# A change to a kernel

A Trainium2 kernel in raw Bass. Each change is traced through the code before it is run; then its result is given, and at the end why.

## The inputs

From the reference program:

~~~python
D_MODEL = 1024
BATCH = 1
SEQ = 256
DEPTH = 1
RET_HEADS = 8
RET_DK = 64
RET_DV = 128
RET_CHUNK = 128
ROPE_BASE = 10000.0
SB_HEADS = 8
SB_DH = 64
SB_BLOCK = 128
PEER_HEADS = 8
N_KEYS = 128
N_EXPERTS = N_KEYS * N_KEYS
PEER_TOPK = 16
PEER_DKEY = 256
PEER_CHUNK = 128
EPS = 1e-6
RET_QK = RET_HEADS * RET_DK
RET_V = RET_HEADS * RET_DV
SB_W = SB_HEADS * SB_DH
IN_SIZES = (RET_QK, RET_QK, RET_V, RET_V, SB_W, SB_W, SB_W, D_MODEL, D_MODEL)
IN_WIDTH = sum(IN_SIZES)
DEPTH_2 = 2
CHUNK = 64
N_MIXERS = 2
N_A_LAYERS = (DEPTH_2 + 1) // 2
N_B_LAYERS = DEPTH_2 // 2
SGU_CHUNK = 2 * CHUNK
SGU_HALF = D_MODEL
SGU_GROUPS = 16
SGU_GROUP_DIM = SGU_HALF // SGU_GROUPS
RWKV_HEAD_DIM = 64
RWKV_HEADS = D_MODEL // RWKV_HEAD_DIM
DECAY_LORA = 64
AAA_LORA = 64
GATE_LORA = 160
GN_EPS = 64e-5
N_SHIFT_MIX = 6
FFN_DIM = 2816
CONV_WIDTH = 3
RMS_EPS = 1e-6
_drawn_inputs = setup_inputs
def setup_inputs(seed=0):
    out = dict(first_inputs(seed))
    for name, value in second_inputs(seed + 1).items():
        if name != "x":
            out[name + "_2"] = value
    return out
def setup_inputs(seed=0):
    import zlib
    import numpy as np
    out = dict(_drawn_inputs(seed))
    spreads = {}
    factors = {'ret_k_norm': 2.995,
     'ret_group_norm': 2.78,
     'sb_q_norm': 3.978,
     'sb_k_norm': 4.257,
     'sgu_b_in_2': 3.666,
     'sgu_g_v_2': 5.213,
     'rwkv_w1_2': 8.0,
     'rwkv_w2_2': 8.0,
     'rwkv_a0_2': 3.331,
     'rwkv_a1_2': 8.0,
     'rwkv_a2_2': 8.0,
     'rwkv_k_k_2': 3.266,
     'rwkv_ln_w_2': 3.01,
     'rwkv_ln_b_2': 7.784,
     'ffn_conv_b_2': 3.216}
    for name, (base, spread) in spreads.items():
        noise = np.random.default_rng([zlib.crc32(name.encode()), seed]).standard_normal(out[name].shape)
        drawn = base * np.exp(spread * noise) if base else spread * noise
        out[name] = __import__('jax').numpy.asarray(drawn.astype(out[name].dtype))
    for name, factor in factors.items():
        out[name] = (out[name] * factor).astype(out[name].dtype)
    return out
~~~

## The kernel

This version passes the check below. Parts that the changes do not touch are left out, as marked.

~~~python
import numpy as np
import concourse.bass as bass
from concourse import mybir
P = 128
D = 1024
KT = D // P
SEQ = 256
TC = SEQ // P
HEADS = 8
DK = 64
DV = 128
N_KEYS = 128
# ... lines 13 to 16 left out
RCH = 64
NRC = SEQ // RCH
PAIRS = 8
EPS = 1e-6
# ... lines 21 to 29 left out
AX = mybir.AxisListType.X
RQ, RK, RV, SQ, SK, SV, RG, GA, GB = 0, 512, 1024, 2048, 2560, 3072, 3584, 4608, 5632
PROJ_W = 6656
CONST_PARTS = [("ident", 128), ("ones", 128), ("iota", 128), ("decay", HEADS * 256), ("cos", 64), ("sin", 64), ("stick_neg", 128),
               ("from_on", 128), ("up_to", 128), ("su", 128), ("iu", 128), ("su16", 128), ("sl16", 128), ("eu", 128), ("head_ones", 128)]
CONST_AT = {}
# ... lines 36 to 44 left out
PARAM_AT = {}
# ... lines 46 to 50 left out
UNIT_W = 2048
RAW_SLOTS = 5
HI_SLOTS = 3
UNIT_PARTS = [("WIN", 26), ("BRET", 4), ("BSB", 2), ("WOUT", 4), ("WQ", 8), ("SV", 4), ("SU", 4), ("WS", 1), ("SOUT", 4),
              ("LORA1", 1), ("K", 4), ("LORA2", 1), ("R", 4), ("GATE1", 1), ("V", 4), ("GATE2", 1), ("WO", 4)]
UNIT_AT = {}
_at = 0
for _n, _w in UNIT_PARTS:
    UNIT_AT[_n] = _at
# ... lines 60 to 62 left out
SPLIT_UNITS = [n for n in range(N_UNITS) if n not in WHOLE_UNITS]
HOST_ORDER = ("WIN", "BRET", "BSB", "WOUT", "WQ", "SV", "SU", "WS", "SOUT", "R", "K", "LORA1", "LORA2", "V", "GATE1", "GATE2", "WO")
IN_RING = {}
# ... lines 66 to 68 left out
SLOT_OF = [n % RAW_SLOTS if n < UNIT_AT["LORA1"] else (n - UNIT_AT["LORA1"]) % RAW_SLOTS for n in range(N_UNITS)]
BEFORE = [max([m for m in range(n) if SLOT_OF[m] == SLOT_OF[n]], default=None) for n in range(N_UNITS)]
N_WIN = 13
ROWS_RING = 8
class BankPlan:
# ... lines 74 to 76 left out
        self.at = {}
        self.next = 0
        self.held = set()
    def hold(self, names):
        self.held = {self.at[n][0] for n in names}
# ... lines 82 to 87 left out
        self.at[name] = (b, self.uses[b], self.fills[b])
        self.uses[b] += 1
        return self.at[name]
class Steps:
    def __init__(self, eng, sem):
        self.eng, self.sem, self.n = eng, sem, 0
    def mark(self, ins):
        ins.then_inc(self.sem, 1)
        self.n += 1
    def sync(self):
        self.eng.wait_ge(self.sem, self.n)
# ... lines 99 to 101 left out
def build(nc, d_x, d_const, d_param, d_rows, d_ring, d_k12, d_u, d_v, d_up, d_down, d_brow, d_final, d_out, upto=99):
    plan = BankPlan()
    sems = {}
    def S(name):
        if name not in sems:
            sems[name] = nc.alloc_semaphore(name)
        return sems[name]
    base = (nc.sbuf_base + 31) // 32 * 32
    total = (nc.sbuf_base + nc.sbuf_bytes_remaining - base) // 4
    def view(name, at, shape, dt=F32):
        return nc.alloc_sbuf_tensor_at(name, [P] + list(shape), dt, offset=base + 4 * at)
    at = 0
# ... lines 114 to 125 left out
    X = keep("X", [TC, D])
    XN = keep("XN", [TC, D])
    XN_AT = at - TC * D
# ... lines 129 to 131 left out
    qk_gain = keep("qk_gain", [4, DK])
    stat = keep("stat", [512])
    EXTRA_AT = at
    at += 1536
    RING_AT = at
# ... lines 137 to 142 left out
    ARENA_AT = RING_AT + (RAW_SLOTS + HI_SLOTS) * UNIT_W
    BROW_W = 3072
    BROW_AT = total - BROW_W
    ARENA_W = BROW_AT - ARENA_AT
    DECAY_AT = CONST_AT["decay"][0]
    def C(name):
        a, w = CONST_AT[name]
        return const[:, a:a + w]
    def col(name, j, n=1):
# ... lines 152 to 157 stand in the diff
    proj = view("proj", ARENA_AT, [TC, PROJ_W])
    a = ARENA_AT + TC * PROJ_W
    qkT = view("qkT", a, [4, 4, SEQ])
    scr = view("scr", a, [TC, 1024])
    a += 4096
    tmp = view("tmp", a, [2, 1024])
    Z = view("Z", a, [4, 384])
    a += 2048
    PT = view("PT", EXTRA_AT, [2, 384])
    W = view("W", a, [4, 384])
    a += 1536
# ... lines 169 to 175 stand in the diff
    SP = view("SP", XN_AT, [4, 384])
    Y = proj[:, :, RQ:RQ + 1024]
    a = ARENA_AT
# ... lines 179 to 318 left out
    PS = [nc.alloc_psum_tensor(f"bank{b}", [P, 512], F32) for b in range(8)]
# ... lines 320 to 329 left out
    def wait_filled(eng, name):
        b, _, fills = plan.at[name]
        eng.wait_ge(filled[b], fills)
        return PS[b]
    def wait_drained(eng, name):
        b, k, _ = plan.at[name]
        eng.wait_ge(drained[b], k + 1)
    def drain(name, ins):
        ins.then_inc(drained[plan.at[name][0]], 1)
# ... lines 339 to 369 left out
    def bc(ap, shape):
        return ap.to_broadcast([P] + list(shape))
    with nc.Block() as block:
        @block.tensor
        def _(pe):
            mm = nc.tensor.matmul
            def fill(name, fills=1):
                b, k, _ = plan.take(name, fills)
                if k:
                    pe.wait_ge(drained[b], k)
                return PS[b]
            def full(name, ins):
                ins.then_inc(filled[plan.at[name][0]], 1)
# ... lines 383 to 385 left out
            def parts(n, kt):
                h = SPLIT_UNITS.index(n)
                hi, lo = (w[:, :].rearrange("p (k n) -> p k n", k=kt) for w in (hi_tile(h), unit_lo[SLOT_OF[n]]))
                return hi, lo, lambda: pe.wait_ge(S("unit_hi_ready"), h + 1), lambda: pe.wait_ge(S("unit_lo_ready"), h + 1)
# ... lines 390 to 392 left out
            def transposes_of_tokens(i, c):
                banks = [2 * c, 2 * c + 1] if i in split_by_token else range(4)
# ... lines 395 to 406 left out
            def rows_first(name, n, x_hi_, x_lo_, i, groups):
                outs = [fill((name, 0, c)) for c in range(TC)]
                at_ = lambda x, k, c: x[:, k, c * P:(c + 1) * P]
                for g, group in enumerate(groups):
                    units = [parts(n + half, 4) for half in group]
                    for c in range(TC):
                        if c and g == 0 and i:
                            transposes_of_tokens(i, c)
                        for half, (hi, _, wait_hi, _) in zip(group, units):
# ... lines 416 to 423 left out
                    for half, (_, lo, _, wait_lo) in zip(group, units):
                        wait_lo()
                        for c in range(TC):
                            for k in range(4):
                                t = mm(outs[c][:, :], at_(x_hi_, 4 * half + k, c), lo[:, k, :], start=False, stop=half == 1 and k == 3)
                            if half:
                                full((name, 0, c), t)
                        if half:
                            release_when_filled(n + half, (name, 0, TC - 1))
                        else:
# ... lines 434 to 440 stand in the diff
                    at_ = lambda x, k, c: x[:, 4 * half + k, c * P:(c + 1) * P]
                    wait_hi()
# ... lines 443 to 454 stand in the diff
                        for k in range(4):
                            if arrived and c == 0:
                                arrived(4 * half + k)
                            mm(outs[c][:, :], at_(x_hi_, k, c), hi[:, k, :], start=half == 0 and k == 0, stop=False)
                            mm(outs[c][:, :], at_(x_lo_, k, c), hi[:, k, :], start=False, stop=False)
                    wait_lo()
                    last_half = half == halves - 1
                    for c in range(TC):
                        for k in range(4):
                            t = mm(outs[c][:, :], at_(x_hi_, k, c), lo[:, k, :], start=False, stop=last_half and k == 3)
                        if last_half:
                            full((name, j, c), t)
                    if last_half:
                        release_when_filled(n + half, (name, j, TC - 1))
                    else:
# ... lines 470 to 475 stand in the diff
                wait_hi()
                for m in range(2):
                    w = slice(m * P, (m + 1) * P)
# ... lines 479 to 489 left out
            def first_cols(name, n, x_hi_, x_lo_, i):
                units = [parts(n + b, KT) for b in range(2)]
                outs = [fill((name, b)) for b in range(2)]
                tile = lambda w, k, m: w[:, k, m * P:(m + 1) * P]
                part = lambda b, m: outs[b][:, m * SEQ:(m + 1) * SEQ]
# ... lines 495 to 505 left out
                for b in range(2):
                    units[b][3]()
                    for m in range(2):
                        for k in range(KT):
                            t = mm(part(b, m), tile(units[b][1], k, m), x_hi_[:, k, :], start=False, stop=k == KT - 1, skip_group_check=True)
                    full((name, b), t)
                    release_when_filled(n + b, (name, b))
# ... lines 513 to 519 stand in the diff
                        m, c = 2 * g + j // 2, j % 2
                        at_ = (RQ, RK, SQ, SK)[s] + m * P
                        t = nc.tensor.transpose(o[:, j * P:(j + 1) * P], proj[:, c, at_:at_ + P], ident)
                    full(("qk", s, g), t)
# ... lines 524 to 533 left out
            def ret_values(h):
                wait_drained(pe, ("proj", 3, 1))
                v = [proj[:, c, RV + h * DV:RV + (h + 1) * DV] for c in range(TC)]
                o = fill(("ry", h))
                wait_drained(pe, ("rs", h))
# ... lines 539 to 551 left out
            def stick_values(half):
                wait_drained(pe, ("proj", 6, 1))
                pe.wait_ge(S("stick_w_ready"), half + 1)
                o = fill(("sb", half))
                for h in range(4):
                    r = slice(DK * (h % 2), DK * (h % 2) + DK)
                    at_ = (h // 2) * SEQ
                    v = [proj[:, c, SV + (4 * half + h) * DK:SV + (4 * half + h + 1) * DK] for c in range(TC)]
# ... lines 560 to 565 stand in the diff
                else:
                    rows("proj", UNIT_AT["WIN"] + 2 * j, j, x_hi, x_lo_attn)
                if upto < 2:
# ... lines 569 to 572 left out
                if j == 7:
                    heads_turned(2)
                    heads_turned(3)
# ... lines 576 to 581 stand in the diff
                if j == 8:
                    stick_scores(0)
                if j == 9:
                    pe.wait_ge(S("const_loaded"), 16)
                    stick_sums(0)
                if j == 10:
                    stick_values(0)
# ... lines 589 to 623 stand in the diff
            first_cols("pq", UNIT_AT["WQ"], x_hi, x_lo, 1)
            for b in range(2, 8):
                cols("pq", UNIT_AT["WQ"] + b, b, x_hi, x_lo)
# ... lines 627 to 639 left out
            def hidden(t, q, first):
# ... lines 641 to 644 left out
                hi, lo = (w.rearrange("p (k e) -> p k e", k=KT) for w in (rows_hi[q % 2][:, :], rows_lo[q][:, :]))
# ... lines 646 to 684 left out
            half_rows = lambda w, h: w[:, h * 512:(h + 1) * 512]
# ... lines 686 to 740 left out
            def cols_by_parts(name, n, b, x_hi_, x_lo_, hi_arrived, lo_arrived):
                hi, lo, wait_hi, wait_lo = parts(n, KT)
# ... lines 743 to 760 left out
            def feed_forward(l):
# ... lines 762 to 768 left out
                def first_up(n, s):
                    tile = lambda w, v, m, k: w[s][v][:, k, m * P:(m + 1) * P]
                    part = lambda v, m: PS[2 * s + v][:, m * SEQ:(m + 1) * SEQ]
# ... lines 772 to 852 left out
            def second_products(b):
                outs = [fill((name, b)) for name in ("w2", "a2")]
                for m in range(2):
                    at_ = (2 * b + m) * P
# ... lines 857 to 897 left out
            for b in range(4):
                o = fill(("g2", b))
                for m in range(2):
                    at_ = (2 * b + m) * P
# ... lines 902 to 1056 left out
            def turned(th):
                pe.wait_ge(S("ys_ready"), 2 * th + 2)
                for b in range(2):
                    o = fill(("yt", th, b), 2)
                    ends = [None, None]
                    for j in range(4):
                        for half in range(2):
                            for par in range(2):
                                r = head(par)
                                at_ = j * P + half * RCH
                                ends[par] = mm(o[r, at_:at_ + RCH], ys[r, 2 * th + half, 4 * b + j, :], ident[r, r], start=True, stop=True)
                    full_by_heads(("yt", th, b), ends)
            def out_rows(j, c):
                o = fill(("wo2", j, c))
                for half in range(2):
                    n = UNIT_AT["WO"] + 2 * j + half
                    hi, lo, wait_hi, wait_lo = parts(n, 4)
# ... lines 1074 to 1100 left out
        def _(sp):
            def load(n, free=False):
                if BEFORE[n] is not None and not free:
                    wait_released(sp, BEFORE[n])
                raw, src = unit_raw[SLOT_OF[n]], d_ring[IN_RING[n]]
# ... lines 1106 to 1193 left out
            if upto >= 7:
# ... lines 1195 to 1206 left out
                for c in range(NRC):
                    for par in range(2):
                        src = vtok[RCH * (c % 2):RCH * (c % 2) + RCH, c // 2, :].rearrange("p (m q v) -> p m q v", m=PAIRS, q=2)[:, :, par, :]
# ... lines 1210 to 1234 left out
        def _(act):
            A = nc.scalar.activation
            step = Steps(act, S("act_steps"))
            def norm_sums(i, before_last=None):
# ... lines 1239 to 1242 left out
                for n, (c, j) in enumerate(order):
# ... lines 1244 to 1247 left out
                    A(XN[:, c, w], X[:, c, w], ACT.Square, scale=1.0 / 32, accum_out=norm_ss(i, c, j)).then_inc(S("norm_ss"), 1)
                    if j:
                        act.wait_ge(S("norm_ss"), 4 * i + n + 1)
                        act.wait_ge(S("norm_ms"), 2 * i + c + 1)
                        A(norm_sd(i, c), norm_ss(i, c, 1), ACT.Sqrt, bias=norm_ss(i, c, 0)).then_inc(S("norm_sd"), 1)
            def hi_of(name, dst, gain=None):
                o = wait_filled(act, name)
                for m in range(2):
                    scale = 1.0 if gain is None else col(gain[0], gain[1] + m)
                    t = A(dst[:, m, :], o[:, m * SEQ:(m + 1) * SEQ], ACT.Copy, scale=scale)
                t.then_inc(S("turned_hi"), 1)
                hi_made[name] = len(hi_made) + 1
# ... lines 1260 to 1266 left out
            def units_ahead(last):
                while made[0] <= last:
                    n = made[0]
                    made[0] += 1
                    if n in WHOLE_UNITS:
                        continue
                    h = SPLIT_UNITS.index(n)
                    if h >= HI_SLOTS and h < len(SPLIT_UNITS) - 1:
                        wait_released(act, SPLIT_UNITS[h - HI_SLOTS])
                    wait_loaded(act, n)
                    A(hi_tile(h)[:, :], unit_raw[SLOT_OF[n]][:, :], ACT.Copy).then_inc(S("unit_hi_ready"), 1)
            def copy(name, dst):
                o = wait_filled(act, name)
                drain(name, A(dst, o[:, :], ACT.Copy))
            norm_sums(0)
            act.wait_ge(S("param_loaded"), 16)
            norm_split(0, "norm_attn", (0, 1))
# ... lines 1284 to 1311 stand in the diff
                    act.wait_ge(S("minus_abs_ready"), (j - 6) // 2)
                    step(A(SP[:, :, :], SP[:, :, :], ACT.Exp))
                    A(SP[:, :, :], SP[:, :, :], ACT.Ln, bias=C("ones")[:, 0:1]).then_inc(S("ln_ready"), 1)
# ... lines 1315 to 1330 stand in the diff
            units_ahead(UNIT_AT["WQ"] + 1)
            norm_sums(1)
            norm_split(1, "norm_ffn")
            units_ahead(UNIT_AT["WQ"] + 2)
# ... lines 1335 to 1341 left out
            def hidden_gelu(t, q):
                act.wait_ge(S("hidden_filled"), t + 1)
                A(table[:, t, :], PS[q % 4][:, 0:SEQ], ACT.Gelu_apprx_tanh).then_inc(S("hidden_used"), 1)
            def hidden_gelu_in_bank(t, q):
                act.wait_ge(S("hidden_filled"), t + 1)
                A(PS[q % 4][:, 0:SEQ], PS[q % 4][:, 0:SEQ], ACT.Gelu_apprx_tanh).then_inc(S("gelu_ready"), 1)
            def hidden_round(i, first=False):
                for q in range(ROWS_RING):
# ... lines 1350 to 1354 left out
                    A(rows_hi[q % 2][:, :], rows_raw[q][:, :], ACT.Copy).then_inc(S("u_hi_ready"), 1)
# ... lines 1356 to 1365 left out
            def half_round(i, in_bank=ROWS_RING):
                for q in range(ROWS_RING):
# ... lines 1368 to 1370 left out
                    A(rows_hi[q % 2][:, :], rows_raw[q][:, :], ACT.Copy).then_inc(S("u_hi_ready"), 1)
# ... lines 1372 to 1379 left out
            def output_round(i, first=False):
                for q in range(ROWS_RING):
# ... lines 1382 to 1385 left out
                    A(rows_hi[q % 2][:, :], rows_raw[q][:, :], ACT.Copy).then_inc(S("v_hi_ready"), 1)
# ... lines 1387 to 1389 left out
                    A(a_hi[q % 2][:, :], table[:, t, :], ACT.Copy).then_inc(S("a_hi_ready"), 1)
# ... lines 1391 to 1428 left out
            def feed_forward(l):
                base_ = FBLOCKS * l
                at_ = PARAM_AT[f"conv{l}"]
# ... lines 1432 to 1579 left out
            def bonus_sums(c):
                o = wait_filled(act, ("bo", c))
                drain(("bo", c), A(bonus[:, c, :], o[:, 0:PAIRS], ACT.Copy))
# ... lines 1583 to 1600 left out
            def rows_deviation(c):
                act.wait_ge(S("ys_ms"), c + 1)
                at_ = 128 + PAIRS * c
                A(stat[:, at_:at_ + PAIRS], stat[:, at_:at_ + PAIRS], ACT.Sqrt).then_inc(S("ys_sd"), 1)
# ... lines 1605 to 1614 left out
            def yg_hi_of(th):
                for b in range(2):
                    act.wait_ge(S("yg_ready"), 2 * th + b + 1)
                    o = PS[plan.at[("yt", th, b)][0]]
                    A(yg_hi[:, 4 * b:4 * b + 4, th * P:(th + 1) * P], o[:, :].rearrange("p (j t) -> p j t", j=4), ACT.Copy).then_inc(S("yg_hi_ready"), 1)
            yg_hi_of(0)
            wait_drained(act, ("y_", NRC - 1))
            A(ysq[:, NRC - 1, :, :], ys[:, NRC - 1, :, :], ACT.Square).then_inc(S("last_squared"), 1)
# ... lines 1623 to 1625 left out
                return
            feed_forward(1)
            norm_sums(6)
        @block.vector
# ... lines 1630 to 1635 stand in the diff
                    ve.wait_ge(S("norm_ss"), 4 * i + norm_order(i).index((c, 0)) + 1)
                    V.tensor_scalar(norm_ss(i, c, 0), norm_ss(i, c, 0), EPS, None, ALU.add).then_inc(S("norm_ms"), 1)
                def scaled(c):
                    ve.wait_ge(S("norm_sd"), 2 * i + c + 1)
                    step(V.reciprocal(norm_rs(i, c), norm_sd(i, c)))
# ... lines 1641 to 1664 left out
            def lo_of(name, dst, hi, gain=None):
                o = wait_filled(ve, name)
                ve.wait_ge(S("turned_hi"), hi_made[name])
                for m in range(2):
                    src = o[:, m * SEQ:(m + 1) * SEQ]
                    hi_m = hi[:, m, :].bitcast(F32)
                    if gain is None:
                        t = V.tensor_tensor(dst[:, m, :], src, hi_m, ALU.subtract)
                    else:
                        t = V.scalar_tensor_tensor(dst[:, m, :], src, col(gain[0], gain[1] + m), hi_m, ALU.mult, ALU.subtract)
                drain(name, t)
            def norm_split(i, gain, x_lo_):
                for b in range(4):
# ... lines 1678 to 1681 left out
                    drain(("xt", i, b), t)
            def copy(name, dst):
                o = wait_filled(ve, name)
                drain(name, V.tensor_copy(dst, o[:, :]))
            def add_rows(name):
                def add(c, j):
                    o = wait_filled(ve, (name, j, c))
                    x = X[:, c, j * 512:(j + 1) * 512]
                    drain((name, j, c), V.tensor_tensor(x, o[:, :], x, ALU.add))
                return add
            norm_rows(0)
            ve.wait_ge(S("param_loaded"), 16)
# ... lines 1694 to 1734 stand in the diff
            def decayed(h):
                o = wait_filled(ve, ("rs", h))
                if h >= 2:
                    wait_filled(ve, ("ry", h - 2))
                step.mark(V.tensor_tensor(PT[:, h % 2, 0:SEQ], o[:, 0:SEQ], decay[:, h, :], ALU.mult))
                drain(("rs", h), V.tensor_tensor(PT[:, h % 2, SEQ:384], o[:, SEQ:384], decay[:, h, 0:P], ALU.mult))
            def stick_logits(half):
                if half:
                    ve.wait_ge(S("stick_w_ready"), half)
                for h in range(4):
# ... lines 1745 to 1748 left out
                    drain(("zs", 4 * half + h), V.tensor_scalar(Z[:, h, P:2 * P], o[:, P:2 * P], DK ** -0.5, None, ALU.mult))
# ... lines 1750 to 1754 left out
            def stick_weights(half):
                for h in range(4):
                    o = wait_filled(ve, ("cum", 4 * half + h))
                    drain(("cum", 4 * half + h), V.tensor_tensor(Z[:, h, :], Z[:, h, :], o[:, 0:384], ALU.subtract))
                wait_drained(ve, ("cum", 4 * half + 3))
                V.tensor_copy(stat[:, 480:481], C("ones")[:, 0:1]).then_inc(S("stick_log_ready"), 1)
# ... lines 1761 to 1818 stand in the diff
            norm_split(1, "norm_ffn", x_lo)
            for b in range(0, 8, 2):
                copy(("pq", b), qT[:, 2 * b:2 * b + 2, :].rearrange("p m t -> p (m t)"))
            index_bank = PS[7][:, 0:16 * TOPK].rearrange("p (m k) -> p m k", m=16)
            first_iota = PS[6][:, 0:TOPK]
# ... lines 1824 to 1840 left out
            for c in range(TC):
# ... lines 1842 to 1855 left out
                flat = lambda h: cand[:, c, h, :, :].rearrange("p a b -> p (a b)")
# ... lines 1857 to 1860 left out
                V.tensor_tensor(g4, best[:, c, :, :], bc(best[:, c, :, 0:1], [HEADS, TOPK]), ALU.subtract).then_inc(S("margin_ready"), 1)
# ... lines 1862 to 1875 left out
            for c in range(TC):
# ... lines 1877 to 1880 left out
                V.tensor_tensor(g4, g4, bc(stat[:, 464:472].unsqueeze(2), [HEADS, TOPK]), ALU.mult).then_inc(S("pick_ready"), 1)
# ... lines 1882 to 1977 left out
            def feed_forward(l):
                base_ = FBLOCKS * l
                at_ = PARAM_AT[f"conv{l}"]
# ... lines 1981 to 2025 left out
            for b in range(4):
                o = wait_filled(ve, ("xt", 4, b))[:, :].rearrange("p (m t) -> p m t", m=2)
                turned += [o[:, 0, :], o[:, 1, :]]
                two = slice(2 * b, 2 * b + 2)
# ... lines 2030 to 2038 left out
            def mix_lo_of(name):
                hi, lo = splits[name]
# ... lines 2041 to 2053 left out
            flat = lambda t: t[:, :, :].rearrange("p m t -> p (m t)")
# ... lines 2055 to 2113 left out
            def masked_pairs(c, name, dst, masks, across=None):
                for b in range(2):
                    o = wait_filled(ve, (name, c, b))
                    two = o[:, :].rearrange("p (j n v) -> p j n v", j=4, n=2)
# ... lines 2118 to 2201 left out
            drain(("y_", c), V.tensor_tensor(ys[:, c, :, :], o, bc(each(64, c).unsqueeze(2), [PAIRS, DK]), ALU.subtract))
# ... lines 2203 to 2346 left out
        at, w = CONST_AT[name]
# ... lines 2348 to 2381 left out
    halves = lambda w: tiles(w).reshape(-1, P, 2, UNIT_W).transpose(0, 2, 1, 3).reshape(-1, P, UNIT_W)
    blank = lambda: np.zeros((1, P, UNIT_W), z)
    lora1, lora2, gate1, gate2 = blank(), blank(), blank(), blank()
    for unit, n, at in ((lora1, "rwkv_w1_2", 0), (lora1, "rwkv_a1_2", 512), (gate1, "rwkv_g1_2", 0)):
# ... lines 2386 to 2408 left out
    rows = np.stack([f[n][0] for n in ("ret_q_norm", "ret_k_norm", "sb_q_norm", "sb_k_norm")])
# ... lines 2410 to 2414 left out
    wide = lambda a: np.broadcast_to(a.reshape(1, -1), (P, a.size))
# ... lines 2416 to 2425 left out
def _program(nc, arrays, upto=99):
# ... lines 2427 to 2437 left out
~~~

## The check

Each version is built for the chip and then run in the instruction-level simulator with its race detector on. The run must end, and the outputs must be finite and agree with the reference within bounds. A version can fail by a data race, a semaphore race, a deadlock, NaN or inf, wrong values, a read of memory that it has not written, or a refusal by the build. The simulator fills memory that was never written with NaN and refuses most reads of bytes that still belong to an earlier tile.

## Change 1, to the kernel above

~~~diff
--- before.py
+++ after.py
@@ -152,6 +152,7 @@
         a = PARAM_AT[name] + j
         return param[:, a:a + n]
     warm = stat[:, 497:504]
+    eps = stat[:, 505:506]
     ident = C("ident")
     decay = C("decay").rearrange("p (h i) -> p h i", h=HEADS)
     cos, sin = (C(n).rearrange("p (c f) -> p c f", c=TC) for n in ("cos", "sin"))
@@ -169,7 +170,8 @@
     x_hi = view("x_hi", XT_AT, [KT, SEQ], F32R)
     x_lo_attn = view("x_lo_attn", a, [KT, SEQ], F32R)
     assert a + 2048 <= total
-    ret_hi, ret_lo = x_hi, x_lo_attn
+    ret_hi, ret_lo = (view(n, ARENA_AT + TC * PROJ_W + KT * SEQ * i, [KT, SEQ], F32R) for i, n in enumerate(("ret_hi", "ret_lo")))
+    ret_junk = view("ret_junk", XN_AT + 1536, [4, DV])
     sb_hi = view("sb_hi", ARENA_AT + SQ, [4, SEQ], F32R)
     sb_lo = view("sb_lo", ARENA_AT + PROJ_W + SQ, [4, SEQ], F32R)
     mix_hi, mix_lo = (view(n, ARENA_AT + TC * PROJ_W + KT * SEQ * i, [KT, SEQ], F32R) for i, n in enumerate(("mix_hi", "mix_lo")))
@@ -434,7 +436,7 @@
                             t.then_inc(S("first_half_done"), 1)
                             halves_done[0] += 1
                             release[n + half] = (S("first_half_done"), halves_done[0])
-            def rows(name, n, j, x_hi_, x_lo_, halves=2, arrived=None, tokens_last=False):
+            def rows(name, n, j, x_hi_, x_lo_, halves=2, arrived=None, tokens_last=False, between=None):
                 outs = [fill((name, j, c)) for c in range(TC)]
                 for half in range(halves):
                     hi, lo, wait_hi, wait_lo = parts(n + half, 4)
@@ -443,12 +445,14 @@
                     if tokens_last and half == halves - 1:
                         for c in range(TC):
                             for k in range(4):
-                                mm(outs[c][:, :], at_(x_hi_, k, c), hi[:, k, :], start=False, stop=False)
+                                mm(outs[c][:, :], at_(x_hi_, k, c), hi[:, k, :], start=half == 0 and k == 0, stop=False)
                                 mm(outs[c][:, :], at_(x_lo_, k, c), hi[:, k, :], start=False, stop=False)
                             wait_lo()
                             for k in range(4):
                                 t = mm(outs[c][:, :], at_(x_hi_, k, c), lo[:, k, :], start=False, stop=k == 3)
                             full((name, j, c), t)
+                            if between and halves == 1 and c == 0:
+                                between()
                         release_when_filled(n + half, (name, j, TC - 1))
                         continue
                     for c in range(TC):
@@ -470,6 +474,8 @@
                         t.then_inc(S("first_half_done"), 1)
                         halves_done[0] += 1
                         release[n + half] = (S("first_half_done"), halves_done[0])
+                        if between:
+                            between()
             def cols(name, n, b, x_hi_, x_lo_, arrived=None):
                 hi, lo, wait_hi, wait_lo = parts(n, KT)
                 o = fill((name, b))
@@ -513,7 +519,8 @@
             pe.wait_ge(S("ident_loaded"), 16)
             transposes_of_norm(0)
             def heads_turned(s):
-                pe.wait_ge(S("qk_ready"), s + 1)
+                for c in range(TC):
+                    wait_drained(pe, ("proj", (0, 1, 4, 5)[s], c))
                 for g in range(2):
                     o = fill(("qk", s, g))
                     for j in range(4):
@@ -560,6 +567,21 @@
                     mm(o[r, at_:at_ + SEQ], v[0], W[:, h, 0:SEQ], start=True, stop=False)
                     t = mm(o[r, at_ + P:at_ + SEQ], v[1], W[:, h, SEQ:384], start=False, stop=True)
                 full(("sb", half), t)
+            def retention_turned(b):
+                o = fill(("rt", b))
+                for j in range(4):
+                    h, c = 2 * b + j // 2, j % 2
+                    wait_drained(pe, ("ry", h))
+                    t = nc.tensor.transpose(o[:, j * P:(j + 1) * P], Y[:, c, h * DV:(h + 1) * DV], ident)
+                full(("rt", b), t)
+            def mixed_turned(banks):
+                for b in banks:
+                    o = fill(("mt", b))
+                    for j in range(4):
+                        k, c = 2 * b + j // 2, j % 2
+                        wait_drained(pe, ("yb", b // 2, c))
+                        t = nc.tensor.transpose(o[:, j * P:(j + 1) * P], Y[:, c, k * P:(k + 1) * P], ident)
+                    full(("mt", b), t)
             for j in range(N_WIN):
                 if j == 0:
                     rows_first("proj", UNIT_AT["WIN"], x_hi, x_lo_attn, 0, ([0], [1]))
@@ -576,6 +598,9 @@
                 if 8 <= j <= 11:
                     ret_values(2 * j - 16)
                     ret_values(2 * j - 15)
+                    plan.hold([("ry", 2 * j - 16), ("ry", 2 * j - 15)])
+                if j == N_WIN - 1:
+                    plan.hold([])
                 if 7 <= j <= 10:
                     ret_scores(2 * j - 14)
                     ret_scores(2 * j - 13)
@@ -589,35 +614,20 @@
                     stick_scores(1)
                 if j == 11:
                     stick_sums(1)
+                if j >= 10:
+                    retention_turned(j - 10)
             if upto < 2:
                 return
             stick_values(1)
-            pe.wait_ge(S("ret_ready"), 1)
-            for b in range(4):
-                o = fill(("rt", b))
-                for j in range(4):
-                    h, c = 2 * b + j // 2, j % 2
-                    t = nc.tensor.transpose(o[:, j * P:(j + 1) * P], Y[:, c, h * DV:(h + 1) * DV], ident)
-                full(("rt", b), t)
-            for b in range(4):
-                wait_drained(pe, ("rt", b))
+            retention_turned(3)
             for j in range(2):
-                rows("ya", UNIT_AT["BRET"] + 2 * j, j, ret_hi, ret_lo)
+                rows("ya", UNIT_AT["BRET"] + 2 * j, j, ret_hi, ret_lo, arrived=None if j else lambda k: wait_drained(pe, ("rt", k // 2)))
             for half in range(2):
                 wait_drained(pe, ("sb", half))
-            for j in range(2):
-                rows("yb", UNIT_AT["BSB"] + j, j, sb_hi, sb_lo, halves=1)
-            pe.wait_ge(S("mixed_ready"), 4)
-            for b in range(4):
-                o = fill(("mt", b))
-                for j in range(4):
-                    k, c = 2 * b + j // 2, j % 2
-                    t = nc.tensor.transpose(o[:, j * P:(j + 1) * P], Y[:, c, k * P:(k + 1) * P], ident)
-                full(("mt", b), t)
-            for b in range(4):
-                wait_drained(pe, ("mt", b))
-            for j in range(2):
-                rows("wo", UNIT_AT["WOUT"] + 2 * j, j, mix_hi, mix_lo, tokens_last=j == 1)
+            rows("yb", UNIT_AT["BSB"], 0, sb_hi, sb_lo, halves=1)
+            rows("yb", UNIT_AT["BSB"] + 1, 1, sb_hi, sb_lo, halves=1, tokens_last=True, between=lambda: mixed_turned((0, 1)))
+            rows("wo", UNIT_AT["WOUT"], 0, mix_hi, mix_lo, arrived=lambda k: wait_drained(pe, ("mt", k // 2)), between=lambda: mixed_turned((2, 3)))
+            rows("wo", UNIT_AT["WOUT"] + 2, 1, mix_hi, mix_lo, tokens_last=True)
             if upto < 3:
                 return
             transposes_of_norm(1)
@@ -1284,28 +1294,48 @@
             units_ahead(0)
             norm_split(0, "norm_attn", (2, 3))
             units_ahead(2)
+            def gated(j):
+                for c in range(TC):
+                    o = wait_filled(act, ("proj", j, c))
+                    drain(("proj", j, c), A(proj[:, c, j * 512:(j + 1) * 512], o[:, :], ACT.Silu if j < 9 else ACT.Sigmoid))
+            def rows_squared(p):
+                for n in range(2):
+                    h = 2 * p + n
+                    act.wait_ge(S("ret_centred"), h + 1)
+                    o = PS[plan.at[("ry", h)][0]]
+                    for c in range(TC):
+                        at_ = 400 + 2 * h + c
+                        A(ret_junk[:, 2 * n + c, :], o[:, c * DV:(c + 1) * DV], ACT.Square, accum_out=stat[:, at_:at_ + 1]).then_inc(S("ret_squared"), 1)
+                act.wait_ge(S("ret_squared"), 4 * p + 4)
+                w = slice(416 + 4 * p, 420 + 4 * p)
+                A(stat[:, w], stat[:, 400 + 4 * p:404 + 4 * p], ACT.Sqrt, scale=1.0 / DV, bias=eps).then_inc(S("ret_sd"), 1)
+            def retention_hi(b):
+                hi_of(("rt", b), ret_hi[:, 2 * b:2 * b + 2, :], ("ret_group_norm", 2 * b))
             for j in range(N_WIN):
                 units_ahead(2 * j + 3)
-                if upto >= 2 and j - 1 in (0, 1, 4, 5):
-                    s = (0, 1, 4, 5).index(j - 1)
-                    act.wait_ge(S("qk_ms"), s + 1)
-                    A(stat[:, 128 + 16 * s:144 + 16 * s], stat[:, 128 + 16 * s:144 + 16 * s], ACT.Sqrt).then_inc(S("qk_sd"), 1)
+                if upto >= 2 and j in (0, 1, 4, 5):
+                    s = (0, 1, 4, 5).index(j)
+                    if s:
+                        act.wait_ge(S("qk_ms"), s)
+                    for c in range(TC):
+                        o = wait_filled(act, ("proj", j, c))
+                        A(tmp[:, 0, c * 512:(c + 1) * 512], o[:, :], ACT.Square).then_inc(S("qk_squared"), 1)
+                elif j < 7:
+                    for c in range(TC):
+                        copy(("proj", j, c), proj[:, c, j * 512:(j + 1) * 512])
                 if upto >= 2 or 2 * j + 4 < UNIT_AT["BRET"]:
                     units_ahead(2 * j + 4)
-                if j >= 7:
-                    for c in range(TC):
-                        o = wait_filled(act, ("proj", j, c))
-                        drain(("proj", j, c), A(proj[:, c, j * 512:(j + 1) * 512], o[:, :], ACT.Silu if j < 9 else ACT.Sigmoid))
+                if upto >= 2 and j in (0, 1, 4, 5):
+                    act.wait_ge(S("qk_ms"), s + 1)
+                    A(stat[:, 128 + 16 * s:144 + 16 * s], stat[:, 64 + 16 * s:80 + 16 * s], ACT.Sqrt, scale=1.0 / DK, bias=eps).then_inc(S("qk_sd"), 1)
+                if 7 <= j < N_WIN - 1 or upto < 2 and j >= 7:
+                    gated(j)
                 if upto < 2:
                     continue
                 if j in (6, 7):
                     for s in (2 * j - 12, 2 * j - 11):
                         for g in range(2):
                             copy(("qk", s, g), qkT[:, s, 2 * g:2 * g + 2, :])
-                if 8 <= j <= 11:
-                    for h in (2 * j - 16, 2 * j - 15):
-                        o = wait_filled(act, ("ry", h))
-                        drain(("ry", h), A(Y[:, :, h * DV:(h + 1) * DV], o[:, 0:256].rearrange("p (c e) -> p c e", c=TC), ACT.Copy))
                 if j == 10:
                     hi_of(("sb", 0), sb_hi[:, 0:2, :])
                 if j in (8, 10):
@@ -1315,16 +1345,21 @@
                 if j in (9, 11):
                     act.wait_ge(S("stick_log_ready"), (j - 7) // 2)
                     A(W[:, :, :], Z[:, :, :], ACT.Exp).then_inc(S("stick_w_ready"), 1)
+                if 8 <= j <= 11:
+                    rows_squared(j - 8)
+                if j >= 11:
+                    retention_hi(j - 11)
             if upto < 2:
                 return
+            for b in (2, 3):
+                retention_hi(b)
             hi_of(("sb", 1), sb_hi[:, 2:4, :])
-            act.wait_ge(S("ret_ms"), 1)
-            A(stat[:, 416:432], stat[:, 416:432], ACT.Sqrt).then_inc(S("ret_sd"), 1)
-            for b in range(4):
-                hi_of(("rt", b), ret_hi[:, 2 * b:2 * b + 2, :], ("ret_group_norm", 2 * b))
-            units_ahead(UNIT_AT["WOUT"] + 2)
+            gated(N_WIN - 1)
+            units_ahead(UNIT_AT["WOUT"] + 1)
             for b in range(4):
                 hi_of(("mt", b), mix_hi[:, 2 * b:2 * b + 2, :])
+                if b == 1:
+                    units_ahead(UNIT_AT["WOUT"] + 2)
             units_ahead(UNIT_AT["WOUT"] + 3)
             if upto < 3:
                 return
@@ -1630,6 +1665,7 @@
         def _(ve):
             V = nc.vector
             step = Steps(ve, S("dve_steps"))
+            V.memset(eps, EPS)
             V.memset(warm[:, :], 1.0).then_inc(S("warm_ready"), 1)
             def norm_rows(i, add=None):
                 def add_eps(c):
@@ -1694,41 +1730,48 @@
             norm_split(0, "norm_attn", x_lo_attn)
             ve.wait_ge(S("const_loaded"), 16)
             ve.wait_ge(S("gain_loaded"), 16)
-            def heads_view(s):
-                at_ = (RQ, RK, SQ, SK)[s]
-                return proj[:, :, at_:at_ + 512].rearrange("p c (h d) -> p c h d", h=HEADS)
             def head_norm(s):
-                x = heads_view(s)
-                flat = proj[:, :, (RQ, RK, SQ, SK)[s]:(RQ, RK, SQ, SK)[s] + 512]
-                for c in range(TC):
-                    wait_drained(ve, ("proj", (0, 1, 4, 5)[s], c))
-                step(V.tensor_tensor(tmp[:, 0, :].rearrange("p (c n) -> p c n", c=TC), flat, flat, ALU.mult))
-                ms = stat[:, 128 + 16 * s:144 + 16 * s]
-                step(V.tensor_reduce(stat[:, 64 + 16 * s:80 + 16 * s], tmp[:, 0, :].rearrange("p (g d) -> p g d", d=DK), AX, ALU.add))
-                V.tensor_scalar(ms, stat[:, 64 + 16 * s:80 + 16 * s], 1.0 / DK, EPS, ALU.mult, ALU.add).then_inc(S("qk_ms"), 1)
+                j, at_ = (0, 1, 4, 5)[s], (RQ, RK, SQ, SK)[s]
+                ve.wait_ge(S("qk_squared"), 2 * s + 2)
+                sums = stat[:, 64 + 16 * s:80 + 16 * s]
+                V.tensor_reduce(sums, tmp[:, 0, :].rearrange("p (g d) -> p g d", d=DK), AX, ALU.add).then_inc(S("qk_ms"), 1)
                 ve.wait_ge(S("qk_sd"), s + 1)
                 rs = stat[:, 192 + 16 * s:208 + 16 * s]
-                step(V.reciprocal(rs, ms))
-                step(V.tensor_tensor(x, x, bc(rs.rearrange("p (c h) -> p c h", c=TC).unsqueeze(3), [TC, HEADS, DK]), ALU.mult))
-                scaled = V.tensor_tensor(x, x, bc(qk_gain[:, s, :].unsqueeze(1).unsqueeze(1), [TC, HEADS, DK]), ALU.mult)
+                step(V.reciprocal(rs, stat[:, 128 + 16 * s:144 + 16 * s]))
+                x = [wait_filled(ve, ("proj", j, c))[:, :].rearrange("p (h d) -> p h d", h=HEADS) for c in range(TC)]
+                y = [proj[:, c, at_:at_ + 512].rearrange("p (h d) -> p h d", h=HEADS) for c in range(TC)]
+                gain = bc(qk_gain[:, s, :].unsqueeze(1), [HEADS, DK])
+                for c in range(TC):
+                    step.mark(V.tensor_tensor(x[c], x[c], bc(rs[:, c * HEADS:(c + 1) * HEADS].unsqueeze(2), [HEADS, DK]), ALU.mult))
+                step.sync()
                 if s >= 2:
-                    scaled.then_inc(S("qk_ready"), 1)
+                    for c in range(TC):
+                        drain(("proj", j, c), V.tensor_tensor(y[c], x[c], gain, ALU.mult))
                     return
-                step(scaled)
+                for c in range(TC):
+                    step.mark(V.tensor_tensor(x[c], x[c], gain, ALU.mult))
+                step.sync()
                 half = DK // 2
-                part = [tmp[:, n // 2, (n % 2) * 512:(n % 2 + 1) * 512].rearrange("p (c h f) -> p c h f", c=TC, h=HEADS) for n in range(4)]
-                x1, x2 = x[:, :, :, 0:half], x[:, :, :, half:DK]
-                wave = lambda t: bc(t.unsqueeze(2), [TC, HEADS, half])
-                for dst, src, t in ((part[0], x1, cos), (part[1], x2, sin), (part[2], x1, sin), (part[3], x2, cos)):
-                    step.mark(V.tensor_tensor(dst, src, wave(t), ALU.mult))
+                first, second = slice(0, half), slice(half, DK)
+                wave = lambda t, c: bc(t[:, c, :].unsqueeze(1), [HEADS, half])
+                part = lambda c, n: tmp[:, 1, c * 512 + n * 256:c * 512 + (n + 1) * 256].rearrange("p (h f) -> p h f", h=HEADS)
+                for n, t in enumerate((cos, sin)):
+                    for c in range(TC):
+                        step.mark(V.tensor_tensor(part(c, n), x[c][:, :, first], wave(t, c), ALU.mult))
                 step.sync()
-                step.mark(V.tensor_tensor(x1, part[0], part[1], ALU.subtract))
-                V.tensor_tensor(x2, part[2], part[3], ALU.add).then_inc(S("qk_ready"), 1)
-            for j in range(7):
                 for c in range(TC):
-                    copy(("proj", j, c), proj[:, c, j * 512:(j + 1) * 512])
-                if upto >= 2 and j in (0, 1, 4, 5):
-                    head_norm((0, 1, 4, 5).index(j))
+                    step.mark(V.tensor_tensor(x[c][:, :, first], x[c][:, :, second], wave(sin, c), ALU.mult))
+                step.sync()
+                for c in range(TC):
+                    step.mark(V.tensor_tensor(x[c][:, :, second], x[c][:, :, second], wave(cos, c), ALU.mult))
+                for c in range(TC):
+                    step.mark(V.tensor_tensor(y[c][:, :, first], part(c, 0), x[c][:, :, first], ALU.subtract))
+                step.sync()
+                for c in range(TC):
+                    drain(("proj", j, c), V.tensor_tensor(y[c][:, :, second], part(c, 1), x[c][:, :, second], ALU.add))
+            if upto >= 2:
+                for s in range(4):
+                    head_norm(s)
             if upto < 2:
                 return
             step.sync()
@@ -1761,58 +1804,74 @@
             def stick_out(half):
                 two = slice(2 * half, 2 * half + 2)
                 lo_of(("sb", half), sb_lo[:, two, :], sb_hi[:, two, :])
+            def centred(p):
+                sums = lambda h: stat[:, 384 + 2 * h:386 + 2 * h]
+                rows_of = lambda h: wait_filled(ve, ("ry", h))[:, 0:SEQ].rearrange("p (c e) -> p c e", c=TC)
+                for h in (2 * p, 2 * p + 1):
+                    step.mark(V.tensor_reduce(sums(h), rows_of(h), AX, ALU.add))
+                step.sync()
+                for h in (2 * p, 2 * p + 1):
+                    y = rows_of(h)
+                    V.scalar_tensor_tensor(y, bc(sums(h).unsqueeze(2), [TC, DV]), -1.0 / DV, y, ALU.mult, ALU.add).then_inc(S("ret_centred"), 1)
+            def scaled_and_gated(p):
+                ve.wait_ge(S("ret_sd"), p + 1)
+                step(V.reciprocal(stat[:, 448 + 4 * p:452 + 4 * p], stat[:, 416 + 4 * p:420 + 4 * p]))
+                for h in (2 * p, 2 * p + 1):
+                    o = wait_filled(ve, ("ry", h))
+                    for c in range(TC):
+                        wait_drained(ve, ("proj", 7 + h // 4, c))
+                        w = slice(h * DV, (h + 1) * DV)
+                        t = V.scalar_tensor_tensor(Y[:, c, w], o[:, c * DV:(c + 1) * DV], stat[:, 448 + 2 * h + c:449 + 2 * h + c],
+                                                   proj[:, c, RG + h * DV:RG + (h + 1) * DV], ALU.mult, ALU.mult)
+                    drain(("ry", h), t)
+            def retention_lo(b):
+                two = slice(2 * b, 2 * b + 2)
+                lo_of(("rt", b), ret_lo[:, two, :], ret_hi[:, two, :], ("ret_group_norm", 2 * b))
             for n in range(4):
                 decayed(2 * n)
                 decayed(2 * n + 1)
                 if n == 1:
                     stick_logits(0)
+                    centred(0)
                 if n == 2:
+                    scaled_and_gated(0)
                     stick_weights(0)
+                    centred(1)
                 if n == 3:
+                    scaled_and_gated(1)
                     stick_out(0)
                     stick_logits(1)
+                    centred(2)
+            scaled_and_gated(2)
             stick_weights(1)
-            for h in range(HEADS):
-                wait_drained(ve, ("ry", h))
-            yh = Y.rearrange("p c (h e) -> p c h e", h=HEADS)
-            sh = scr[:, :, :].rearrange("p c (h e) -> p c h e", h=HEADS)
-            per = lambda a: stat[:, a:a + 16].rearrange("p (c h) -> p c h", c=TC)
-            wide = lambda a: bc(per(a).unsqueeze(3), [TC, HEADS, DV])
-            step(V.tensor_reduce(per(384), yh, AX, ALU.add))
-            step(V.tensor_scalar(stat[:, 384:400], stat[:, 384:400], 1.0 / DV, None, ALU.mult))
-            step(V.tensor_tensor(yh, yh, wide(384), ALU.subtract))
-            step(V.tensor_tensor(scr[:, :, :], Y, Y, ALU.mult))
-            step(V.tensor_reduce(per(400), sh, AX, ALU.add))
-            V.tensor_scalar(stat[:, 416:432], stat[:, 400:416], 1.0 / DV, EPS, ALU.mult, ALU.add).then_inc(S("ret_ms"), 1)
-            for j in (7, 8):
-                for c in range(TC):
-                    wait_drained(ve, ("proj", j, c))
-            step(V.tensor_tensor(Y, Y, proj[:, :, RG:RG + 1024], ALU.mult))
+            centred(3)
+            retention_lo(0)
+            scaled_and_gated(3)
+            for b in (1, 2, 3):
+                retention_lo(b)
             stick_out(1)
-            ve.wait_ge(S("ret_sd"), 1)
-            step(V.reciprocal(stat[:, 400:416], stat[:, 416:432]))
-            V.tensor_tensor(yh, yh, wide(400), ALU.mult).then_inc(S("ret_ready"), 1)
-            for b in range(4):
+            def mixed_lo(b):
                 two = slice(2 * b, 2 * b + 2)
-                lo_of(("rt", b), ret_lo[:, two, :], ret_hi[:, two, :], ("ret_group_norm", 2 * b))
-            for j in range(9, 13):
-                for c in range(TC):
-                    wait_drained(ve, ("proj", j, c))
+                lo_of(("mt", b), mix_lo[:, two, :], mix_hi[:, two, :])
+            gates = lambda at_, c, j: proj[:, c, at_ + j * 512:at_ + (j + 1) * 512]
+            half_rows = lambda c, j: Y[:, c, j * 512:(j + 1) * 512]
             for j in range(2):
                 for c in range(TC):
+                    wait_drained(ve, ("proj", 9 + j, c))
                     o = wait_filled(ve, ("ya", j, c))
-                    drain(("ya", j, c), V.tensor_tensor(Y[:, c, j * 512:(j + 1) * 512], o[:, :], proj[:, c, GA + j * 512:GA + (j + 1) * 512], ALU.mult))
+                    drain(("ya", j, c), V.tensor_tensor(half_rows(c, j), o[:, :], gates(GA, c, j), ALU.mult))
             for j in range(2):
                 for c in range(TC):
+                    wait_drained(ve, ("proj", 11 + j, c))
+                    wait_drained(ve, ("ya", j, c))
                     o = wait_filled(ve, ("yb", j, c))
-                    t_ = tmp[:, c, j * 512:(j + 1) * 512]
-                    drain(("yb", j, c), V.tensor_tensor(t_, o[:, :], proj[:, c, GB + j * 512:GB + (j + 1) * 512], ALU.mult))
-                    wait_drained(ve, ("yb", j, c))
-                    y_ = Y[:, c, j * 512:(j + 1) * 512]
-                    V.tensor_tensor(y_, y_, t_, ALU.add).then_inc(S("mixed_ready"), 1)
-            for b in range(4):
-                two = slice(2 * b, 2 * b + 2)
-                lo_of(("mt", b), mix_lo[:, two, :], mix_hi[:, two, :])
+                    step(V.tensor_tensor(o[:, :], o[:, :], gates(GB, c, j), ALU.mult))
+                    drain(("yb", j, c), V.tensor_tensor(half_rows(c, j), o[:, :], half_rows(c, j), ALU.add))
+                    if j and not c:
+                        mixed_lo(0)
+                        mixed_lo(1)
+            mixed_lo(2)
+            mixed_lo(3)
             norm_rows(1, add_rows("wo"))
             if upto < 3:
                 return
~~~

### Trace

1. Hunks in order.
 - `eps = stat[:, 505:506]`: a new [P,1] constant in `stat`.
 - `ret_hi`/`ret_lo` move from `x_hi`/`x_lo_attn` to the `qkT` bytes. `ret_junk` is 512 words at XN_AT+1536.
 - `rows` gains `between`, and `tokens_last` gains a start flag.
 - `heads_turned` waits on the drains of "proj" 0, 1, 4, 5 instead of `qk_ready`.
 - `retention_turned` and `mixed_turned` fill banks "rt" and "mt".
 - The PE loop gets `plan.hold` over "ry" banks, and `retention_turned(j - 10)` for j = 10 to 12.
 - The PE tail gets finer waits.
 - ACT gets `gated`, `rows_squared`, `retention_hi`, squares of proj into `tmp[:, 0]`, and the copies of proj 2, 3, 6. Semaphores: `qk_squared`, `qk_ms`, `ret_squared`, `ret_sd`.
 - DVE gets the `eps` memset, a `head_norm` that works in PSUM, `centred`, `scaled_and_gated`, `retention_lo` and `mixed_lo`.

2. `eps`: `V.memset(eps, EPS)` is first on DVE. ACT first reads it after `act.wait_ge(S("qk_ms"), s + 1)`, which a later DVE reduce increments. The Trainium skill (VectorE) says that a held DVE instruction starts only after earlier ones finish, and the DVE queue is strict FIFO, so the value is there. Column 505 is outside `warm` (497:504) and outside the new 384:464.

3. `ret_hi`/`ret_lo` over `qkT`: `ret_hi` covers s = 0, 1 and `ret_lo` covers s = 2, 3. Could a score matmul still read them? `ret_scores(7)` and `stick_scores(1)` are issued at j = 10 before `retention_turned(0)`. Every write to `ret_hi`/`ret_lo` follows `wait_filled` of an "rt" bank, and the skill states that matmuls complete in program order. Closed by `o = wait_filled(act, name)` in `hi_of`.

4. `ret_junk`: `SP` is 4*384 = 1536 words, so 1536..2048 is free of it and ends with XN. `rows_squared` rewrites it after `act.wait_ge(S("ret_squared"), 4 * p + 4)`. No overlap.

5. `head_norm`: s = 0 waits `qk_squared` >= 2, and ACT rewrites `tmp[:, 0]` only after `qk_ms` >= s. The rotation: part 0 = x1 cos, part 1 = x1 sin; then x1 becomes x2 sin and x2 becomes x2 cos; y1 = part 0 - x1, y2 = part 1 + x2. Each dependent group follows `step.sync()`, and every instruction has at most one PSUM tensor input. The values are right. The drain of proj comes from DVE, and `heads_turned` waits on it.

6. `Y` over RQ/RK: `scaled_and_gated(0)` writes `Y[:, c, 0:256]`. It needs "ry" 0 filled, and PE filled that after the head transposes. Closed.

7. PSUM banks. `fill` does `pe.wait_ge(drained[b], k)`, so a fill waits for the bank's last user to be drained. The body of `take` is left out up to `self.at[name] = (b, ...)`; the state is `self.next` and `self.held`, which reads as a cyclic choice over 8 banks that steps over held ones. Call ry0's bank 0.
 - j = 8: ry0 = 0, ry1 = 1, held {0,1}; rs2 = 2, rs3 = 3, zs0..3 = 4..7.
 - j = 9: proj9 = 2, 3; ry2 = 4, ry3 = 5, held {4,5}; rs4 = 6, rs5 = 7; cum0..3 = 0..3. cum0 needs ry0 drained by `scaled_and_gated(0)`, whose inputs include centred(0) and ACT's `rows_squared(0)`. DVE reaches it after `decayed(5)`, and rs5 is already filled. No block.
 - j = 10: proj10 = 6, 7; ry4 = 0, ry5 = 1, held {0,1}; rs6 = 2, rs7 = 3; sb0 = 4, which needs ry2 drained by `scaled_and_gated(1)`, reachable after `decayed(7)`; zs4 = 5, zs5 = 6, zs6 = 7, zs7 = 2; rt0 = 3.

8. j = 11: proj11 = 4 and 5 (sb0 drained by `stick_out(0)`, zs4 by `stick_logits(1)`). ry6 = 6, ry7 = 7, held {6,7}. Then `stick_sums(1)`: cum4 = 0 and cum5 = 1 wait for ry4 and ry5, drained by `scaled_and_gated(2)`, which DVE reaches. cum6 = 2 waits for zs7, drained. cum7 = 3 is the bank of rt0.
 Does the result depend on the holds? Between rt0 and cum7 there are proj11 (2), ry (2), cum4..6 (3), so cum7 is the eighth take after rt0. A cycle of 8 returns to rt0's bank without any skip.

9. Who drains rt0? Only `retention_lo(0)`, through `lo_of` and its `drain(name, t)`; ACT's `hi_of` drains nothing. On DVE the order is:
 `scaled_and_gated(2)`
 `stick_weights(1)`
 `centred(3)`
 `retention_lo(0)`
 `stick_weights(1)` runs `o = wait_filled(ve, ("cum", 4 * half + h))` for h = 0..3, so its last trip waits for cum7 to be filled. PE cannot fill cum7 until `drained[3]` counts rt0. DVE cannot reach `retention_lo(0)` until cum7 is filled.

10. Could another engine break the cycle? ACT at j = 11 waits `stick_log_ready` >= 2, incremented at the end of `stick_weights(1)`, and then `rows_squared(3)` waits `ret_centred` >= 7, from `centred(3)`. Only after these does it run `retention_hi(0)`, which `lo_of` needs through `turned_hi`. So ACT also stands behind cum7. PE is in order and holds `fill(("cum", 7))`. The cycle PE to DVE to PE is closed, and it depends on no timing.

11. Remaining places. `mixed_turned((0, 1))` waits for yb(0, c), which DVE drains before it needs yb(1, 0); `mixed_lo(0)` follows yb(1, 0), which is filled before `between()` runs. `gated(N_WIN - 1)` is late but its banks are needed only later. In `tokens_last`, `start=half == 0 and k == 0` gives the one-half call its first flag, and for two halves the second half keeps False. Nothing earlier than step 9 is found.

12. Weighing: the arithmetic, the aliases and the semaphore counts close. The fault is the bank of rt0, taken at j = 10 but drained only behind `stick_weights(1)`, while cum7 comes back to that bank eight takes later. On every schedule PE and DVE would stop there. The one reservation is the unprinted body of `take`; a choice that is not cyclic could avoid the bank. The forecast is a deadlock.

Verdict before the run: it deadlocks (chance of passing: 12 in 100).

### Result

The version deadlocked.

~~~text
DeadlockException: Deadlock detected!
simulate(): machine quiescent with 42 timeline(s) still parked — deadlock:
  core 0 I-11816: parked on SemWait { wait: SyncWait { sync_type: semaphore, id: 103, ant_name: Some("bank3_filled"), wait_mode: sem_ge_imm, wait_value: Some(10), wait_reg: None }, receive_overhead_ns: 7 }
  core 0 I-1218: parked on SemWait { wait: SyncWait { sync_type: semaphore, id: 111, ant_name: Some("bank3_drained"), wait_mode: sem_ge_imm, wait_value: Some(9), wait_reg: None }, receive_overhead_ns: 29 }
  core 0 I-14327: parked on SemWait { wait: SyncWait { sync_type: semaphore, id: 123, ant_name: Some("unit_hi_ready"), wait_mode: sem_ge_imm, wait_value: Some(28), wait_reg: None }, receive_overhead_ns: 35 }
[cut]
~~~

## Trying a fix

Step 9 found it: `bank3_drained` 9 is the PE wait in `fill` for cum7, `bank3_filled` 10 the DVE wait in `stick_weights(1)`; rt0 is bank 3's ninth use. Per step 10, both `retention_hi(0)` and `retention_lo(0)` must precede their cum7-dependent waits. The message is cut.

~~~diff
--- before.py
+++ after.py
@@ -1348,10 +1348,9 @@
                 if 8 <= j <= 11:
                     rows_squared(j - 8)
-                if j >= 11:
-                    retention_hi(j - 11)
+                if j >= 10:
+                    retention_hi(j - 10)
             if upto < 2:
                 return
-            for b in (2, 3):
-                retention_hi(b)
+            retention_hi(3)
             hi_of(("sb", 1), sb_hi[:, 2:4, :])
             gated(N_WIN - 1)
@@ -1844,7 +1843,7 @@
                     centred(2)
             scaled_and_gated(2)
+            retention_lo(0)
             stick_weights(1)
             centred(3)
-            retention_lo(0)
             scaled_and_gated(3)
             for b in (1, 2, 3):
~~~

ACT reaches `retention_hi(0)` after `rows_squared(2)`, DVE `retention_lo(0)` after `scaled_and_gated(2)`; rt0 needs only ry0 and ry1 drained, so neither waits for cum7. The order of bank takes is unchanged, so later banks stay where they were. `turned_hi` counts follow ACT's new order through `hi_made`. Remaining fills through wo1 close on paper; the risk is a race or deadlock that the first stop hid. Chance of passing: 85 in 100.

The patched version passed the check.

The run confirms that the ring is gone and that the later fills complete. It was not run on a chip. The patch cures the fault and keeps rt0 at j = 10; `stick_weights(1)` now follows rt0's drain on DVE. "needs only ry0 and ry1" omits rs7, the user of bank 3 before rt0, whose drain `fill` also waits for. That bank order and the count of nine uses rest partly on left-out lines. The hunks were not tested alone.

## Why change 1 failed

The deciding rule is in the code: `fill` waits until the bank's last user is drained, so everything on the way to that drain has to run without the fill that comes next on the bank. Before the change PE filled the rt banks only after the whole loop, so no cum fill stood behind one of them.

Either move alone leaves a cycle, because `lo_of` waits for `turned_hi`, and ACT stood behind `stick_log_ready` as DVE stood behind cum7. A chip would hang too, since the Trainium skill (hangs) names unsatisfiable semaphore waits as a cause; not run.

The trace in hindsight. The forecast was right. Steps 7 to 10 decided it and hold: they give the bank, the take that returns to it, and the waits on DVE and ACT in front of its drain.

Steps 7 and 8 rested on the left-out body of `take`. The counts in the message fit the cyclic choice that they assumed.

Step 2 is thinly argued: the later reduce need not be a held instruction. The patched version passed with those lines as they are. No second fault showed.

To carry over. When a PSUM fill is moved earlier into a loop with a rotating bank plan, count the takes to that bank's next use. Check that every engine on the path to its drain gets there without waiting for that next fill.
